# A change to a kernel

A Trainium2 kernel in Tile for eight cores. Each change is traced through the code before it is run; then its result is given, and at the end why.

## The reference

~~~python
import math
import jax, jax.numpy as jnp
from jax import lax
import numpy as np
D_MODEL = 1024
BATCH = 1
SEQ = 1024
DEPTH = 2
N_MIXERS = 2
EXPAND = 2
D_INNER = EXPAND * D_MODEL
CONF_KERNEL = 31
HEADDIM = 64
SSD_HEADS = D_INNER // HEADDIM
SSD_GROUPS = 4
D_STATE = 128
SSD_CONV = 5
CHUNK = 128
SSD_CONV_DIM = D_INNER + 2 * SSD_GROUPS * D_STATE
SSD_IN = D_INNER + SSD_CONV_DIM + 2 * SSD_HEADS
N_CONF_LAYERS = (DEPTH + 1) // 2
N_SSD_LAYERS = DEPTH // 2
EPS = 1e-5
kernel_name = "bidir_conformer_ssd_hybrid"
def rmsnorm(x, w):
    xf = x.astype(jnp.float32)
    y = xf * lax.rsqrt(jnp.mean(xf * xf, axis=-1, keepdims=True) + EPS)
    return (y * w.astype(jnp.float32)).astype(x.dtype)
def layernorm(x, w, b):
    xf = x.astype(jnp.float32)
    mu = jnp.mean(xf, axis=-1, keepdims=True)
    xc = xf - mu
    var = jnp.mean(xc * xc, axis=-1, keepdims=True)
    y = xc * lax.rsqrt(var + EPS)
    return (y * w.astype(jnp.float32) + b.astype(jnp.float32)).astype(x.dtype)
def dwconv_centred(x, w, b):
    width, ch = w.shape
    pad = (width - 1) // 2
    y = lax.conv_general_dilated(
        x, w[:, None, :].astype(x.dtype), window_strides=(1,), padding=[(pad, pad)],
        dimension_numbers=("NWC", "WIO", "NWC"), feature_group_count=ch)
    return y + b.astype(x.dtype)
def conformer_mixer(h, w_in, dw_w, dw_b, ln_w, ln_b, w_out):
    proj = h @ w_in
    v, g, z = jnp.split(proj, 3, axis=-1)
    u = v * jax.nn.sigmoid(g)
    u = dwconv_centred(u, dw_w, dw_b)
    u = layernorm(u, ln_w, ln_b)
    u = jax.nn.silu(u) * jax.nn.silu(z)
    return u @ w_out
def ssd_chunked(x, dt, A, B, C):
    in_dtype = x.dtype
    f32 = jnp.float32
    x, dt, A, B, C = (t.astype(f32) for t in (x, dt, A, B, C))
    b, s, H, P = x.shape
    G, N = B.shape[2], B.shape[3]
    hpg = H // G
    nc = s // CHUNK
    xdt = (x * dt[..., None]).reshape(b, nc, CHUNK, G, hpg, P)
    a = (dt * A).reshape(b, nc, CHUNK, G, hpg)
    a = jnp.transpose(a, (0, 3, 4, 1, 2))
    Bc = B.reshape(b, nc, CHUNK, G, N)
    Cc = C.reshape(b, nc, CHUNK, G, N)
    acs = jnp.cumsum(a, axis=-1)
    diff = acs[..., :, None] - acs[..., None, :]
    mask = jnp.tril(jnp.ones((CHUNK, CHUNK), dtype=bool))
    Lmat = jnp.where(mask, jnp.exp(jnp.where(mask, diff, 0.0)), 0.0)
    CB = jnp.einsum("bclgn,bcsgn->bgcls", Cc, Bc)
    M = CB[:, :, None] * Lmat
    y_diag = jnp.einsum("bghcls,bcsghp->bclghp", M, xdt)
    decay_states = jnp.exp(acs[..., -1:] - acs)
    states = jnp.einsum("bclgn,bghcl,bclghp->bcghpn", Bc, decay_states, xdt)
    chunk_decay = jnp.exp(acs[..., -1])
    def step(hstate, inp):
        dec, st = inp
        return hstate * dec[..., None, None] + st, hstate
    h0 = jnp.zeros((b, G, hpg, P, N), f32)
    _, state_in = lax.scan(step, h0, (jnp.moveaxis(chunk_decay, 3, 0), jnp.moveaxis(states, 1, 0)))
    state_in = jnp.moveaxis(state_in, 0, 1)
    y_off = jnp.einsum("bclgn,bcghpn,bghcl->bclghp", Cc, state_in, jnp.exp(acs))
    y = (y_diag + y_off).reshape(b, s, H, P)
    return y.astype(in_dtype)
def ssd_mixer(h, w_in, conv_w, conv_b, dt_bias, A_log, D_skip, norm_w, w_out):
    b, s, _ = h.shape
    proj = h @ w_in
    z = proj[..., :D_INNER]
    xBC = proj[..., D_INNER:D_INNER + SSD_CONV_DIM]
    dt_raw = proj[..., D_INNER + SSD_CONV_DIM:]
    xBC = jax.nn.silu(dwconv_centred(xBC, conv_w, conv_b))
    xs = xBC[..., :D_INNER].reshape(b, s, SSD_HEADS, HEADDIM)
    Bm = xBC[..., D_INNER:D_INNER + SSD_GROUPS * D_STATE].reshape(b, s, SSD_GROUPS, D_STATE)
    Cm = xBC[..., D_INNER + SSD_GROUPS * D_STATE:].reshape(b, s, SSD_GROUPS, D_STATE)
    dt = jax.nn.softplus(dt_raw.reshape(b, s, 2, SSD_HEADS).astype(jnp.float32)
                         + dt_bias.astype(jnp.float32))
    A = -jnp.exp(A_log.astype(jnp.float32))
    y_fwd = ssd_chunked(xs, dt[:, :, 0], A[0], Bm, Cm)
    flip = lambda t: jnp.flip(t, axis=1)
    y_bwd = flip(ssd_chunked(flip(xs), flip(dt[:, :, 1]), A[1], flip(Bm), flip(Cm)))
    y = y_fwd + y_bwd + xs * D_skip[:, None].astype(xs.dtype)
    y = y.reshape(b, s, D_INNER)
    y = rmsnorm(y * jax.nn.silu(z), norm_w)
    return y @ w_out
def setup_float32(seed: int = 0) -> dict:
    key = jax.random.key(0)
    ks = jax.random.split(key, 20)
    f32 = jnp.float32
    NC, NS = N_CONF_LAYERS, N_SSD_LAYERS
    x = jax.random.normal(ks[0], (BATCH, SEQ, D_MODEL), f32)
    norm_w = 1.0 + 0.02 * jax.random.normal(ks[1], (DEPTH, D_MODEL), f32)
    final_norm_w = 1.0 + 0.02 * jax.random.normal(ks[2], (D_MODEL,), f32)
    cm_w_in = jax.random.normal(ks[3], (NC, D_MODEL, 3 * D_INNER), f32) * D_MODEL ** -0.5
    cm_dw_w = jax.random.normal(ks[4], (NC, CONF_KERNEL, D_INNER), f32) * CONF_KERNEL ** -0.5
    cm_dw_b = 0.02 * jax.random.normal(ks[5], (NC, D_INNER), f32)
    cm_ln_w = 1.0 + 0.02 * jax.random.normal(ks[6], (NC, D_INNER), f32)
    cm_ln_b = 0.02 * jax.random.normal(ks[7], (NC, D_INNER), f32)
    cm_w_out = jax.random.normal(ks[8], (NC, D_INNER, D_MODEL), f32) * D_INNER ** -0.5
    ssd_w_in = jax.random.normal(ks[9], (NS, D_MODEL, SSD_IN), f32) * D_MODEL ** -0.5
    ssd_conv_w = jax.random.normal(ks[10], (NS, SSD_CONV, SSD_CONV_DIM), f32) * SSD_CONV ** -0.5
    ssd_conv_b = 0.02 * jax.random.normal(ks[11], (NS, SSD_CONV_DIM), f32)
    u = jax.random.uniform(ks[12], (NS, 2, SSD_HEADS), f32)
    dt0 = jnp.exp(u * (math.log(0.1) - math.log(0.001)) + math.log(0.001))
    ssd_dt_bias = dt0 + jnp.log(-jnp.expm1(-dt0))
    ssd_A_log = jnp.log(jax.random.uniform(ks[13], (NS, 2, SSD_HEADS), f32, 1.0, 16.0))
    ssd_D = 1.0 + 0.1 * jax.random.normal(ks[14], (NS, SSD_HEADS), f32)
    ssd_norm_w = 1.0 + 0.02 * jax.random.normal(ks[15], (NS, D_INNER), f32)
    ssd_w_out = jax.random.normal(ks[16], (NS, D_INNER, D_MODEL), f32) * D_INNER ** -0.5
    return {"x": x, "norm_w": norm_w, "final_norm_w": final_norm_w,
            "cm_w_in": cm_w_in, "cm_dw_w": cm_dw_w, "cm_dw_b": cm_dw_b,
            "cm_ln_w": cm_ln_w, "cm_ln_b": cm_ln_b, "cm_w_out": cm_w_out,
            "ssd_w_in": ssd_w_in, "ssd_conv_w": ssd_conv_w, "ssd_conv_b": ssd_conv_b,
            "ssd_dt_bias": ssd_dt_bias, "ssd_A_log": ssd_A_log, "ssd_D": ssd_D,
            "ssd_norm_w": ssd_norm_w, "ssd_w_out": ssd_w_out}
def reference_float32(x, norm_w, final_norm_w, cm_w_in, cm_dw_w, cm_dw_b, cm_ln_w, cm_ln_b, cm_w_out,
              ssd_w_in, ssd_conv_w, ssd_conv_b, ssd_dt_bias, ssd_A_log, ssd_D, ssd_norm_w, ssd_w_out):
    h = x
    for i in range(DEPTH):
        hn = rmsnorm(h, norm_w[i])
        j = i // N_MIXERS
        if i % N_MIXERS == 0:
            out = conformer_mixer(hn, cm_w_in[j], cm_dw_w[j], cm_dw_b[j], cm_ln_w[j], cm_ln_b[j], cm_w_out[j])
        else:
            out = ssd_mixer(hn, ssd_w_in[j], ssd_conv_w[j], ssd_conv_b[j], ssd_dt_bias[j], ssd_A_log[j],
                            ssd_D[j], ssd_norm_w[j], ssd_w_out[j])
        h = h + out
    return rmsnorm(h, final_norm_w)
_drawn_inputs = setup_float32
def setup_float32(seed=0):
    import zlib
    import numpy as np
    out = dict(_drawn_inputs(seed))
    spreads = {}
    factors = {'final_norm_w': 2.783,
     'cm_dw_b': 3.303,
     'cm_ln_w': 5.369,
     'cm_ln_b': 6.457,
     'ssd_conv_b': 2.683,
     'ssd_norm_w': 3.952}
    for name, (base, spread) in spreads.items():
        noise = np.random.default_rng([zlib.crc32(name.encode()), seed]).standard_normal(out[name].shape)
        drawn = base * np.exp(spread * noise) if base else spread * noise
        out[name] = __import__('jax').numpy.asarray(drawn.astype(out[name].dtype))
    for name, factor in factors.items():
        out[name] = (out[name] * factor).astype(out[name].dtype)
    return out
def setup_inputs():
    return {k: jnp.asarray(v).astype(jnp.bfloat16) for k, v in setup_float32(0).items()}
def reference(**inputs):
    out = reference_float32(**{k: v.astype(jnp.float32) for k, v in inputs.items()})
    return jax.tree.map(lambda v: v.astype(jnp.bfloat16), out)
~~~

## The kernel

This version passes the check below. Parts that the changes do not touch are left out, as marked.

~~~python
from contextlib import ExitStack
import concourse.bass as bass
from concourse import mybir
from concourse.replica_groups import PhysicalAddress, get_dma_mask_from_physical, logical_to_physical_core_id
BF = mybir.dt.bfloat16
F32 = mybir.dt.float32
ACT = mybir.ActivationFunctionType
ALU = mybir.AluOpType
ENG = mybir.EngineType
G = [list(range(8))]
EPS = 1e-5
def input_shard_spec():
    return {}
def kernel(tc, ins, outs):
    nc = tc.nc
    x = ins["x"][0]
    out = outs[0][0]
    sdma = nc.sync.dma_start
    gdma = nc.gpsimd.dma_start
    with (
        tc.sbuf_pool(name="const", bufs=1) as cp,
        tc.sbuf_pool(name="big", bufs=1) as bp,
        tc.sbuf_pool(name="work", bufs=2) as wp,
        tc.psum_pool(name="psum", bufs=1) as pp,
        tc.tile_pool(name="dram", bufs=1, space=bass.MemoryType.DRAM) as dp,
        ExitStack() as order,
    ):
        def k4(name, shape):
            return bp.tile(shape, BF, name=name, tag="k4", bufs=7)
        def k2(name, shape):
            return bp.tile(shape, BF, name=name, tag="k2", bufs=10)
        def k8(name, shape):
            return bp.tile(shape, BF, name=name, tag="k8", bufs=4)
        def ps_mm(name="mm"):
            return pp.tile([128, 512], F32, name=name, tag="mm", bufs=4)
        def ps_acc(name="acc"):
            return pp.tile([128, 512], F32, name=name, tag="acc", bufs=2)
        def ps_tp(name="tp"):
            return pp.tile([128, 1024], BF, name=name, tag="tp", bufs=2)
# ... lines 40 to 54 left out
        dww = cp.tile([32, 256], BF, name="dww")
        nc.vector.memset(dww[:], 0.0)
        sdma(out=dww[0:31, :], in_=ins["cm_dw_w"][0][:, bass.ds(pid * 256, 256)])
        vec = cp.tile([38, 128], BF, name="vec")
# ... lines 59 to 69 left out
        rowb = cp.tile([128, 5, 4], BF, name="rowb")
# ... lines 71 to 73 left out
        warm = cp.tile([128, 512], BF, name="warm")
        nc.vector.memset(warm[:], 0.5)
        def keep_warm(n):
            ps = pp.tile([128, 512], F32, name="wps", tag="tp", bufs=2)
            for _ in range(n):
                nc.tensor.matmul(ps[:], lhsT=warm[:, 0:128], rhs=warm[:], start=True, stop=True)
        keep_warm(15)
        onesf = cp.tile([128, 128], F32, name="onesf")
        nc.gpsimd.memset(onesf[:], 1.0)
        identf = cp.tile([128, 128], F32, name="identf")
        nc.gpsimd.affine_select(out=identf[:], in_=onesf[:], compare_op=ALU.is_equal, fill=0.0, base=0,
                                pattern=[[-1, 128]], channel_multiplier=1)
        ident = cp.tile([128, 128], BF, name="ident")
        nc.vector.tensor_copy(out=ident[:], in_=identf[:])
        mhalf = cp.tile([128, 8], F32, name="mhalf")
        nc.gpsimd.memset(mhalf[:], -0.5)
        vecn = cp.tile([16, 128], BF, name="vecn")
        gdma(out=vecn[:], in_=ins["norm_w"].rearrange("l (k p) -> (l k) p", p=128))
        onemean = cp.tile([128, 1], BF, name="onemean")
        nc.vector.memset(onemean[:], 1.0 / 2048)
        onesb = cp.tile([128, 128], BF, name="onesb")
        nc.vector.memset(onesb[:], 1.0)
        hid = cp.tile([128, 32], BF, name="hid")
        nc.vector.tensor_tensor(out=hid[:], in0=ident[:, 0:32], in1=ident[:, 32:64], op=ALU.add)
        nc.vector.tensor_tensor(out=hid[:], in0=hid[:], in1=ident[:, 64:96], op=ALU.add)
        nc.vector.tensor_tensor(out=hid[:], in0=hid[:], in1=ident[:, 96:128], op=ALU.add)
        nc.vector.tensor_scalar(out=hid[:], in0=hid[:], scalar1=0.5, scalar2=None, op0=ALU.mult)
        ss = cp.tile([128, 8], F32, name="ss")
        rs = cp.tile([128, 8], F32, name="rs")
        dgx = k2("dgx", [128, 8, 128])
        hnT = [k8(f"hnT{h}", [128, 8, 512]) for h in range(2)]
        def sq_x(i):
            nc.scalar.activation(out=junk[:], in_=xt[i][:, 0, :], func=ACT.Square, accum_out=ss[:, 2 * i:2 * i + 1])
            nc.vector.scalar_tensor_tensor(out=h1[:], in0=xt[i][:, 1, :], scalar=1.0, in1=xt[i][:, 1, :], op0=ALU.mult, op1=ALU.mult,
                                           accum_out=ss[:, 2 * i + 1:2 * i + 2])
        def fin_x(i):
            sl = slice(2 * i, 2 * i + 2)
            nc.vector.tensor_scalar(out=rs[:, sl], in0=ss[:, sl], scalar1=1.0 / 1024, scalar2=EPS, op0=ALU.mult, op1=ALU.add)
            nc.gpsimd.tensor_tensor(out=rs[:, sl], in0=rs[:, sl], in1=mhalf[:, 0:2], op=ALU.pow)
        def dg_x(i):
            for t in (2 * i, 2 * i + 1):
                nc.vector.tensor_scalar(out=dgx[:, t, :], in0=ident[:], scalar1=rs[:, t:t + 1], scalar2=None, op0=ALU.mult)
        junk = wp.tile([128, 1024], BF, name="junk", tag="junk", bufs=1)
        h1 = bp.tile([128, 1024], F32, name="h1")
        def xpose(half):
            for k in range(8):
                ps = ps_mm("tx")
                for t in range(4):
                    i = 4 * half + t
                    nc.tensor.matmul(ps[:, t * 128:(t + 1) * 128], lhsT=xt[i // 2][:, i % 2, k * 128:(k + 1) * 128],
                                     rhs=dgx[:, i, :], start=True, stop=True)
                if k % 2 == 0:
                    nc.vector.tensor_scalar(out=hnT[half][:, k, :], in0=ps[:], scalar1=vn[:, k:k + 1], scalar2=None, op0=ALU.mult)
                else:
                    nc.scalar.activation(out=hnT[half][:, k, :], in_=ps[:], func=ACT.Copy, scale=vn[:, k:k + 1])
        def proj(w, cb, half):
            ps = ps_mm()
            for k in range(8):
                nc.tensor.matmul(ps[:], lhsT=w[:, k, cb * 128:(cb + 1) * 128], rhs=hnT[half][:, k, :], start=(k == 0), stop=(k == 7))
            return ps
        upad = []
        for cb in range(2):
            u = k2(f"upad{cb}", [128, 1056])
            nc.vector.memset(u[:, 0:15], 0.0)
            nc.vector.memset(u[:, 1039:1056], 0.0)
            upad.append(u)
        def glu(cb, half, between=None):
            pv = proj(wv[0], cb, half)
            if between:
                between()
            pg = proj(wv[1], cb, half)
            th = wp.tile([128, 512], BF, name="th", tag="th")
            nc.scalar.activation(out=th[:], in_=pg[:], func=ACT.Tanh, scale=0.5)
            nc.vector.scalar_tensor_tensor(out=upad[cb][:, 15 + half * 512:15 + half * 512 + 512], in0=th[:], scalar=1.0,
                                           in1=pv[:], op0=ALU.add, op1=ALU.mult)
# ... lines 149 to 156 left out
        vn = cp.tile([128, 16], F32, name="vn")
# ... lines 158 to 165 left out
        trile = cp.tile([128, 128], F32, name="trile")
        nc.gpsimd.affine_select(out=trile[:], in_=onesf[:], compare_op=ALU.is_ge, fill=0.0, base=0,
                                pattern=[[1, 128]], channel_multiplier=-1)
        trige = cp.tile([128, 128], F32, name="trige")
        nc.gpsimd.affine_select(out=trige[:], in_=onesf[:], compare_op=ALU.is_ge, fill=0.0, base=0,
                                pattern=[[-1, 128]], channel_multiplier=1)
        mask2 = cp.tile([128, 2, 128], BF, name="mask2")
        nc.gpsimd.tensor_copy(out=mask2[:, 0, :], in_=trile[:])
        nc.gpsimd.tensor_copy(out=mask2[:, 1, :], in_=trige[:])
        lsel = cp.tile([128, 2, 128], BF, name="lsel")
        nc.gpsimd.tensor_scalar(out=lsel[:], in0=mask2[:], scalar1=-1.0, scalar2=1.0, op0=ALU.mult, op1=ALU.add)
        glu(0, 0)
        glu(1, 0, between=lambda: xpose(1))
        vps = ps_tp("vps")
        nc.tensor.transpose(vps[:, 0:38], vec[:], ident[0:38, 0:38])
        vc = cp.tile([128, 38], F32, name="vc")
# ... lines 182 to 186 left out
        dwT = cp.tile([128, 2, 32], BF, name="dwT")
        nc.vector.tensor_copy(out=dwT[:], in_=dps[:, 0:64].rearrange("p (a b) -> p a b", a=2))
        dwst = cp.tile([128, 2, 4, 8], BF, name="dwst")
        for cb in range(2):
            for q in range(4):
                for cg in range(4):
                    nc.gpsimd.tensor_copy(out=dwst[32 * q:32 * q + 32, cb, cg, :], in_=dwT[32 * cg:32 * cg + 32, cb, 8 * q:8 * q + 8])
        wd = bp.tile([128, 2, 32, 32], BF, name="wd", tag="k5", bufs=1)
        for cb in range(2):
            nc.gpsimd.tensor_tensor(
                out=wd[:, cb],
                in0=dwst[:, cb].rearrange("p g i -> p (g i)").unsqueeze(2).broadcast_to([128, 32, 32]),
                in1=hid[:].unsqueeze(1).broadcast_to([128, 32, 32]), op=ALU.mult)
        wo1 = bp.tile([128, 16, 1024], BF, name="wo1", tag="k32", bufs=1)
        wo1src = ins["cm_w_out"][0].rearrange("(k p) n -> p k n", p=128)
        usts = [k8(f"ust{cb}", [128, 4, 1032]) for cb in range(2)]
        uds = [[dp.tile([128, w], BF, name=f"ud{cb}{i}") for i, w in enumerate((527, 529))] for cb in range(2)]
        def bounce(cb, part):
            sdma(out=uds[cb][part][:], in_=upad[cb][:, 527 * part:527 + 529 * part])
        def spread(cb, part):
            for q in range(4):
                e = 527 - 8 * q
                dst, src = (usts[cb][32 * q:32 * q + 32, :, 0:e], uds[cb][0][:, 8 * q:527]) if part == 0 else (
                    usts[cb][32 * q:32 * q + 32, :, e:1032], uds[cb][1][:, 0:1032 - e])
                sdma(out=dst, in_=src.rearrange("(g c) t -> c g t", c=32))
        def wo1_load(c):
            sdma(out=wo1[:, 4 * c:4 * c + 4, :], in_=wo1src[:, 4 * c:4 * c + 4, :])
        xown = bp.tile([128, 1024], BF, name="xown")
        sdma(out=xown[:], in_=x[bass.ds(pid * 128, 128), :])
        win2 = ins["ssd_w_in"][0].rearrange("(k p) n -> p k n", p=128)
        wbc = bp.tile([128, 8, 128], BF, name="wbc")
        wx = bp.tile([128, 8, 256], BF, name="wx")
        wzd = bp.tile([128, 8, 264], BF, name="wzd")
# ... lines 220 to 242 left out
        rowf = cp.tile([128, 20], F32, name="rowf")
        nc.vector.tensor_copy(out=rowf[:], in_=rowb[:].rearrange("p a b -> p (a b)"))
        arow = cp.tile([128, 8], F32, name="arow")
        nc.scalar.activation(out=arow[:], in_=rowf[:, 8:16], func=ACT.Exp)
        nc.vector.tensor_scalar(out=arow[:], in0=arow[:], scalar1=-1.0, scalar2=None, op0=ALU.mult)
        zs = [k2(f"zs{cb}", [128, 8, 128]) for cb in range(2)]
        us = [k2(f"us{cb}", [128, 8, 128]) for cb in range(2)]
        zr = [k2(f"zr{cb}", [128, 8, 128]) for cb in range(2)]
        ur = [k2(f"ur{cb}", [128, 8, 128]) for cb in range(2)]
        dgw = k4("dgw", [128, 16, 128])
        for i in range(16):
            nc.vector.tensor_scalar(out=dgw[:, i, :], in0=ident[:], scalar1=vc[:, i:i + 1], scalar2=None, op0=ALU.mult)
        def zproj(cb, half):
            pz = proj(wv[2], cb, half)
            nc.scalar.activation(out=zs[cb][:, half * 4:half * 4 + 4, :], in_=pz[:].rearrange("p (s t) -> p s t", s=4), func=ACT.Silu)
        def conv31(cb):
            for half in range(2):
                ps = ps_acc("cv")
                for i in range(8):
                    for cg in range(4):
                        nc.tensor.matmul(ps[32 * cg:32 * cg + 32, :], lhsT=wd[:, cb, cg * 8 + i, :],
                                         rhs=usts[cb][:, cg, half * 512 + i:half * 512 + i + 512],
                                         start=(i == 0), stop=(i == 7), tile_position=(0, 32 * cg))
                nc.scalar.activation(out=us[cb][:, half * 4:half * 4 + 4, :], in_=ps[:].rearrange("p (s t) -> p s t", s=4),
                                     func=ACT.Identity, bias=vc[:, 18 + cb:19 + cb])
# ... lines 268 to 271 left out
        conv31(1)
        usq = [k2(f"usq{cb}", [128, 8, 128]) for cb in range(2)]
        stl = cp.tile([128, 8, 4], F32, name="stl")
        str_ = cp.tile([128, 8, 4], F32, name="str_")
        epsr = cp.tile([128, 8, 4], F32, name="epsr")
        nc.vector.memset(epsr[:], 0.0)
        nc.vector.memset(epsr[:].rearrange("p s (c k) -> p (s c) k", k=2)[:, :, 1:2], EPS / 16)
        mrc = cp.tile([128, 128], BF, name="mrc")
# ... lines 280 to 282 left out
        for cb in range(2):
            for half in range(2):
                sl = slice(4 * half, 4 * half + 4)
                nc.vector.tensor_tensor(out=usq[cb][:, sl, :], in0=us[cb][:, sl, :], in1=us[cb][:, sl, :], op=ALU.mult)
        for cb in range(2):
            for j in range(8):
                for kind, src in enumerate((us, usq)):
                    o = 4 * j + 2 * cb + kind
                    nc.tensor.matmul(mps[:, o:o + 1], lhsT=src[cb][:, j, :], rhs=onemean[:], start=True, stop=True)
        nc.vector.tensor_tensor(out=stl[:], in0=mps[:, 0:32].rearrange("p (s t) -> p s t", t=4), in1=epsr[:], op=ALU.add)
        zproj(1, 1)
        keep_warm(2)
        with tc.collective(replica_groups=G, shared_outs=[t[:] for t in zr + ur] + [str_[:]], sems=5) as cc:
            parts = [(zr[0], zs[0]), (ur[0], us[0]), (ur[1], us[1]), (str_, stl), (zr[1], zs[1])]
            def send(i):
                r, m = parts[i]
                return cc.remote_dma_broadcast_einops(r[:], m[:], remote_sem=cc.sems[i], rearrange="R p S t -> S p R t")
            incs = [send(i) for i in range(4)]
            cc.wait_inc(cc.sems[3], incs[3], acquire=[str_[:]])
            lst = cp.tile([128, 4], F32, name="lst")
            nc.vector.reduce_sum(out=lst[:, 0:2], in_=str_[:].rearrange("p r (c k) -> p k (r c)", k=2), axis=mybir.AxisListType.X)
            nc.vector.scalar_tensor_tensor(out=lst[:, 2:3], in0=lst[:, 0:1], scalar=lst[:, 0:1], in1=lst[:, 1:2], op0=ALU.mult, op1=ALU.subtract)
            nc.vector.tensor_scalar(out=lst[:, 2:3], in0=lst[:, 2:3], scalar1=-1.0, scalar2=EPS, op0=ALU.mult, op1=ALU.max)
            nc.gpsimd.tensor_tensor(out=lst[:, 3:4], in0=lst[:, 2:3], in1=mhalf[:, 0:1], op=ALU.pow)
            incs.append(send(4))
            for i in (0, 1, 2, 4):
                cc.wait_inc(cc.sems[i], incs[i], acquire=[parts[i][0][:]])
        dgl = cp.tile([128, 128], BF, name="dgl")
        nc.vector.tensor_scalar(out=dgl[:], in0=ident[:], scalar1=lst[:, 3:4], scalar2=None, op0=ALU.mult)
        nc.vector.scalar_tensor_tensor(out=mrc[:, 0:1], in0=lst[:, 0:1], scalar=-1.0, in1=lst[:, 3:4], op0=ALU.mult, op1=ALU.mult)
        sb2 = ps_mm("sb2")
        nc.tensor.matmul(sb2[:, 0:128], lhsT=onesb[:], rhs=dgl[:], start=True, stop=True)
        rstd = cp.tile([128, 128], BF, name="rstd")
# ... lines 316 to 318 left out
        mrow = cp.tile([128, 128], BF, name="mrow")
# ... lines 320 to 323 left out
        dg = bp.tile([128, 3, 5, 128], BF, name="dg", tag="k5", bufs=1)
        for b in (2, 0, 1):
            for t in range(5):
                col = 21 + 5 * b + t
                nc.gpsimd.tensor_scalar(out=dg[:, b, t, :], in0=ident[:], scalar1=vc[:, col:col + 1], scalar2=None, op0=ALU.mult)
        yts = {}
        def ln_y(cb, q):
            yt = yts[cb, q] = wp.tile([128, 4, 128], BF, name="yt", tag="yt", bufs=4)
            nc.vector.tensor_tensor(out=yt[:], in0=ur[cb][:, 4 * q:4 * q + 4, :], in1=rstd[:].unsqueeze(1).broadcast_to([128, 4, 128]), op=ALU.mult)
        def ln_mm(cb, q):
            sl = slice(4 * q, 4 * q + 4)
            ps = ps_mm("ln")
            for j in range(4):
                s = 2 * (4 * q + j) + cb
                reg = ps[:, j * 128:(j + 1) * 128]
                nc.tensor.matmul(reg, lhsT=dgw[:, s, :], rhs=yts[cb, q][:, j, :], start=True, stop=False)
                nc.tensor.matmul(reg, lhsT=lnr[:, s * 128:(s + 1) * 128], rhs=mrow[:], start=False, stop=True)
            sg = wp.tile([128, 4, 128], BF, name="sg", tag="sg")
            nc.scalar.activation(out=sg[:], in_=ps[:].rearrange("p (a b) -> p a b", a=4), func=ACT.Silu)
            nc.vector.tensor_tensor(out=gT[:, cb, sl, :], in0=sg[:], in1=zr[cb][:, sl, :], op=ALU.mult)
        cq = [(cb, q) for cb in range(2) for q in range(2)]
        for a in cq:
# ... lines 346 to 349 left out
        def wo_mm(n, i):
            cb, r = i // 8, i % 8
            nc.tensor.matmul(po[n][:, 0:256], lhsT=gT[:, cb, r, :], rhs=wo1[:, 2 * r + cb, n * 256:(n + 1) * 256], start=(i == 0), stop=(i == 15))
        h1b = k2("h1b", [128, 1024])
        hs = [k2(f"hs{n}", [128, 2, 2, 128]) for n in range(2)]
        sq = cp.tile([128, 4], F32, name="sq")
        def h1_out(n):
            ns = slice(n * 256, (n + 1) * 256)
            nc.vector.tensor_tensor(out=h1b[:, ns], in0=po[n][:, 0:256], in1=xown[:, ns], op=ALU.add)
            nc.vector.tensor_tensor(out=h1[:, ns], in0=po[n][:, 0:256], in1=xown[:, ns], op=ALU.add)
            nc.scalar.activation(out=junk[:, 0:256], in_=h1[:, ns], func=ACT.Square, accum_out=sq[:, n:n + 1])
        def h1_t(n):
            tp = ps_tp("tph")
            for k in range(2):
                nc.tensor.transpose(tp[:, k * 128:(k + 1) * 128], h1b[:, (2 * n + k) * 128:(2 * n + k + 1) * 128], ident[:])
            nc.vector.tensor_tensor(out=hs[n // 2][:, n % 2], in0=tp[:, 0:256].rearrange("p (k t) -> p k t", k=2),
                                    in1=vn[:, 8 + 2 * n:10 + 2 * n].unsqueeze(2).broadcast_to([128, 2, 128]), op=ALU.mult)
# ... lines 367 to 375 left out
        def hrk(k):
            return hr[k // 4][:, (k % 4) // 2, :, k % 2, :]
        rsall = cp.tile([128, 8, 1], F32, name="rsall")
        rs1 = cp.tile([128, 1], F32, name="rs1")
        jb = [(half, ps_acc("pb")) for half in range(2)]
        def pj(job, n):
            half, ps = job
            for k in (2 * n, 2 * n + 1):
                nc.tensor.matmul(ps[:], lhsT=wbc[:, k, :], rhs=hrk(k)[:, half * 4:half * 4 + 4, :], start=(k == 0), stop=(k == 7))
        with tc.collective(replica_groups=G, shared_outs=[hr[0][:], hr[1][:], rsall[:]], sems=5) as cc:
            def send(n):
                return cc.remote_dma_broadcast_einops(hr[n // 2][:, n % 2], hs[n // 2][:, n % 2], remote_sem=cc.sems[n], repeat="R p k t -> S p R k t")
            incs = [send(n) for n in range(3)]
            cc.wait_inc(cc.sems[0], incs[0], acquire=[hr[0][:, 0]])
            for job in jb:
                pj(job, 0)
            h1_t(3)
            incs.append(send(3))
            rsm = cp.tile([128, 1], F32, name="rsm")
            nc.vector.reduce_sum(out=rsm[:], in_=sq[:], axis=mybir.AxisListType.X)
            nc.vector.tensor_scalar(out=rsm[:], in0=rsm[:], scalar1=1.0 / 1024, scalar2=EPS, op0=ALU.mult, op1=ALU.add)
            nc.gpsimd.tensor_tensor(out=rs1[:], in0=rsm[:], in1=mhalf[:, 0:1], op=ALU.pow)
            n2 = cc.remote_dma_broadcast_einops(rsall[:], rs1[:], remote_sem=cc.sems[4], repeat="R p f -> S p R f")
            for n in range(1, 4):
                cc.wait_inc(cc.sems[n], incs[n], acquire=[hr[n // 2][:, n % 2]])
            cc.wait_inc(cc.sems[4], n2, acquire=[rsall[:]])
        wo2 = bp.tile([128, 16, 1024], BF, name="wo2")
        nc.vector.tensor_copy(out=wo2[:, :, 0:1], in_=rsall[:, 0:1, :].broadcast_to([128, 16, 1]))
        wo2src = ins["ssd_w_out"][0].rearrange("(k p) n -> p k n", p=128)
        fnw = bp.tile([128, 1024], BF, name="fnw")
        DI = bp.tile([128, 4, 128], BF, name="DI")
        for h in range(4):
            nc.vector.tensor_scalar(out=DI[:, h, :], in0=ident[:], scalar1=rowf[:, 16 + h:17 + h], scalar2=None, op0=ALU.mult)
        zg = k4("zg", [128, 8, 256])
        rawx = k4("rawx", [128, 2, 1028])
        rawb = k2("rawb", [128, 1028])
        for b in range(2):
            nc.vector.memset(rawx[:, b, 0:2], 0.0)
# ... lines 414 to 416 left out
        dtr = cp.tile([128, 2, 8, 4], F32, name="dtr")
        def zmm(c, ps, n):
            for k in (2 * n, 2 * n + 1):
                nc.tensor.matmul(ps[:, 0:264], lhsT=hrk(k)[:, c, :], rhs=wzd[:, k, :], start=(k == 0), stop=(k == 7))
        def zout(c, ps):
            nc.vector.scalar_tensor_tensor(out=dtr[:, :, c, :], in0=ps[:, 256:264].rearrange("p (d j) -> p d j", d=2),
                                           scalar=rsall[:, c, :], in1=rowf[:, 0:8].rearrange("p (d j) -> p d j", d=2), op0=ALU.mult, op1=ALU.add)
            nc.scalar.activation(out=zg[:, c, :], in_=ps[:, 0:256], func=ACT.Silu, scale=rsall[:, c, :])
        Rd = [k8(f"Rd{d}", [128, 8, 512]) for d in range(2)]
        drs = [wp.tile([128, 128], BF, name="dr", tag="dr", bufs=8) for t in range(8)]
        for t in range(8):
            nc.vector.tensor_scalar(out=drs[t][:], in0=ident[:], scalar1=rsall[:, t, :], scalar2=None, op0=ALU.mult)
        pz = [ps_mm("pz") for c in range(4)]
        for n in range(3):
# ... lines 431 to 433 left out
            for c in range(4):
                zmm(c, pz[c], n)
        rsb = k2("rsb", [128, 1024])
        def rsrow(half):
            pr = pp.tile([128, 512], F32, name="pr", tag="tp", bufs=2)
            for t in range(4):
                nc.tensor.matmul(pr[:, t * 128:(t + 1) * 128], lhsT=onesb[:], rhs=drs[4 * half + t][:], start=True, stop=True)
            nc.scalar.activation(out=rsb[:, half * 512:(half + 1) * 512], in_=pr[:], func=ACT.Copy)
# ... lines 442 to 452 left out
        dtv = cp.tile([128, 64], F32, name="dtv")
        av = cp.tile([128, 64], F32, name="av")
        def v4(t):
            return t[:].rearrange("p (d c j) -> p d c j", d=2, c=8)
# ... lines 457 to 459 left out
        av16 = cp.tile([128, 64], BF, name="av16")
        nc.vector.tensor_copy(out=av16[:], in_=av[:])
        corder = (3, 4, 2, 5, 1, 6, 0, 7)
        def rgen(c, d, eng):
            o = 32 * d + 4 * c
            eng.tensor_tensor(out=Rd[d][:, c, :].rearrange("p (h l) -> p h l", h=4), in0=mask2[:, d, :].unsqueeze(1).broadcast_to([128, 4, 128]),
                              in1=av16[:, o:o + 4].unsqueeze(2).broadcast_to([128, 4, 128]), op=ALU.mult)
# ... lines 467 to 473 left out
        def xproj(b, half):
            ps = ps_mm("px")
            for k in range(8):
                nc.tensor.matmul(ps[:], lhsT=wx[:, k, b * 128:(b + 1) * 128], rhs=hrk(k)[:, half * 4:half * 4 + 4, :],
                                 start=(k == 0), stop=(k == 7))
            nc.vector.tensor_tensor(out=rawx[:, b, 2 + half * 512:514 + half * 512], in0=ps[:], in1=rsb[:, half * 512:(half + 1) * 512], op=ALU.mult)
        xproj(0, 0)
        pf = ps_mm("pf")
        for d in range(2):
            nc.tensor.matmul(pf[:, 32 * d:32 * d + 32], lhsT=(trile if d == 0 else trige)[:], rhs=av[:, 32 * d:32 * d + 32], start=True, stop=True)
        pt = ps_mm("pt")
        nc.tensor.matmul(pt[:, 0:64], lhsT=onesf[:], rhs=av[:], start=True, stop=True)
        Fc = cp.tile([128, 64], F32, name="Fc")
        nc.vector.tensor_copy(out=Fc[:], in_=pf[:, 0:64])
        wst = cp.tile([128, 64], F32, name="wst")
# ... lines 489 to 491 left out
        dec = cp.tile([128, 64], F32, name="dec")
        nc.scalar.activation(out=dec[:], in_=pt[:, 0:64], func=ACT.Exp)
        expF = cp.tile([128, 64], F32, name="expF")
        nc.scalar.activation(out=expF[:], in_=Fc[:], func=ACT.Exp)
        Es, Xd = {}, {}
        def expo(c):
            pD = ps_mm("pD")
            for d in range(2):
                nc.tensor.matmul(pD[:], lhsT=lsel[:, d, :], rhs=Rd[d][:, c, :], start=(d == 0), stop=(d == 1))
            E = Es[c] = wp.tile([128, 512], BF, name="E", tag="E", bufs=5)
            nc.scalar.activation(out=E[:], in_=pD[:], func=ACT.Exp)
        for c in corder[:4]:
            rgen(c, 0, nc.vector)
            rgen(c, 1, nc.gpsimd)
        bown = k2("bown", [128, 1024])
        for half in range(2):
            ps = ps_acc("cv5")
# ... lines 509 to 514 left out
        late = bp.tile([128, 12, 1024], BF, name="late", tag="k32", bufs=1)
        bcT = k4("bcT", [128, 2, 1024])
        Hin = late[:, 8:12, :].rearrange("p a (b d e) -> p (a b) d e", b=2, d=2)
        Mall = late[:, 0:8, :].rearrange("p c (d h t) -> p c d h t", d=2, h=4)
        for d in range(2):
            nc.gpsimd.memset(Hin[:, 0 if d == 0 else 7, d, :], 0.0)
        with tc.collective(replica_groups=G, shared_outs=[bcT[:]], sems=1, alternate_barrier_sems=True) as cc:
            for arm in tc.SwitchCoreId([ENG.Pool], n=128):
                for to in (arm.logical ^ 1, int(arm.logical)):
                    phys = logical_to_physical_core_id(to, arm.node_id_4)
                    pa = PhysicalAddress.from_phys(phys, node_id=arm.node_id_4)
                    cc.remote_dma(bcT[:, arm.logical % 2, :], bown[:], remote_sem=cc.sems[0], pid=pa.pnc, routing_id=pa.rid,
                                  dma_engine_mask=get_dma_mask_from_physical(arm.pa.phys, phys))
            cc.wait_inc(cc.sems[0], 32, acquire=[bcT[:]])
        for c in corder[4:]:
            rgen(c, 0, nc.vector)
            rgen(c, 1, nc.gpsimd)
        xch = k4("xch", [128, 2, 1024])
        def convx(b, half):
            ps = ps_acc("cv5x")
            for t in range(5):
                nc.tensor.matmul(ps[:], lhsT=dg[:, b, t, :], rhs=rawx[:, b, half * 512 + t:half * 512 + t + 512], start=(t == 0), stop=(t == 4))
            nc.scalar.activation(out=xch[:, b, half * 512:(half + 1) * 512], in_=ps[:], func=ACT.Silu, bias=vc[:, 36 + b:37 + b])
# ... lines 538 to 540 left out
        xtm = k4("xtm", [128, 8, 256])
        btm = k2("btm", [128, 8, 128])
        cbs = k4("cbs", [128, 8, 2, 128])
        xw = [k4(f"xw{d}", [128, 8, 4, 64]) for d in range(2)]
        def cbmm(half):
            pcb = pp.tile([128, 512], F32, name="pcb", tag="tp", bufs=2)
            for i in range(4):
                cs = slice((4 * half + i) * 128, (4 * half + i + 1) * 128)
                nc.tensor.matmul(pcb[:, i * 128:(i + 1) * 128], lhsT=bcT[:, 0, cs], rhs=bcT[:, 1, cs], start=True, stop=True)
            nc.vector.tensor_tensor(out=cbs[:, 4 * half:4 * half + 4], in0=pcb[:].rearrange("p (a t) -> p a t", a=4).unsqueeze(2).broadcast_to([128, 4, 2, 128]),
                                    in1=mask2[:].unsqueeze(1).broadcast_to([128, 4, 2, 128]), op=ALU.mult)
        def mmul(c):
            nc.vector.tensor_tensor(out=Mall[:, c], in0=Es[c][:].rearrange("p (h t) -> p h t", h=4).unsqueeze(1).broadcast_to([128, 2, 4, 128]),
                                    in1=cbs[:, c].unsqueeze(2).broadcast_to([128, 2, 4, 128]), op=ALU.mult)
        def xdtm(c):
            xd = Xd[c] = wp.tile([128, 2, 4, 64], BF, name="xd", tag="xd", bufs=4)
            nc.gpsimd.tensor_tensor(out=xd[:], in0=xtm[:, c, :].rearrange("p (h e) -> p h e", h=4).unsqueeze(1).broadcast_to([128, 2, 4, 64]),
                                    in1=v4(dtv)[:, :, c, :].unsqueeze(3).broadcast_to([128, 2, 4, 64]), op=ALU.mult)
        def xtr(half):
            tpx = pp.tile([128, 1024], BF, name="tpx", tag="mm", bufs=4)
            for i in range(4):
                c = 4 * half + i
                for b in range(2):
                    o = i * 256 + b * 128
                    nc.tensor.transpose(tpx[:, o:o + 128], xch[:, b, c * 128:(c + 1) * 128], ident[:])
            nc.vector.tensor_copy(out=xtm[:, 4 * half:4 * half + 4, :], in_=tpx[:].rearrange("p (c f) -> p c f", c=4))
        def xw_fwd(lo, hi):
            nc.vector.tensor_tensor(out=xw[0][:, lo:hi].rearrange("p c h e -> p (c h) e"), in0=xtm[:, lo:hi, :].rearrange("p c (h e) -> p (c h) e", h=4),
                                    in1=wst[:, 4 * lo:4 * hi].unsqueeze(2).broadcast_to([128, 4 * (hi - lo), 64]), op=ALU.mult)
        def xw_bwd_hi(lo, hi):
            nc.vector.tensor_tensor(out=xw[1][:, lo:hi].rearrange("p c h e -> p (c h) e"), in0=xtm[:, lo:hi, :].rearrange("p c (h e) -> p (c h) e", h=4),
                                    in1=wst[:, 32 + 4 * lo:32 + 4 * hi].unsqueeze(2).broadcast_to([128, 4 * (hi - lo), 64]), op=ALU.mult)
        def xw_bwd(c):
            o = 32 + 4 * c
            nc.gpsimd.tensor_tensor(out=xw[1][:, c], in0=xtm[:, c, :].rearrange("p (h e) -> p h e", h=4),
                                    in1=wst[:, o:o + 4].unsqueeze(2).broadcast_to([128, 4, 64]), op=ALU.mult)
        sbw = [bp.tile([128, 256], BF, name=f"sbw{i}", tag="sbw", bufs=3) for i in range(7)]
        Sps = {}
        def smm(step, d, ps):
            c = step if d == 0 else 7 - step
            nc.tensor.matmul(ps[:, 0:256], lhsT=btm[:, c, :], rhs=xw[d][:, c].rearrange("p h e -> p (h e)"), start=True, stop=True)
        def state(step):
            Sps[step] = ps_mm("sS") if step < 4 else pp.tile([128, 512], F32, name="sS", tag="tp", bufs=2)
            smm(step, 0, Sps[step])
        def state_b(step):
            ps = pp.tile([128, 512], F32, name="sT", tag="tp", bufs=2)
            smm(step, 1, ps)
            dst = Hin[:, 6, 1, :] if step == 0 else sbw[step][:]
            nc.scalar.activation(out=dst, in_=ps[:, 0:256], func=ACT.Copy)
        Dh = {}
        def chain(step, d):
            eng = nc.vector if d == 0 else nc.gpsimd
            c = step if d == 0 else 7 - step
            cn = c + 1 if d == 0 else c - 1
            o = 32 * d + 4 * c
            if step == 0:
                if d == 0:
                    nc.vector.tensor_copy(out=Hin[:, 1, 0, :], in_=Sps[0][:, 0:256])
                return
            dh = wp.tile([128, 256], BF, name=f"dh{d}", tag=f"dh{d}", bufs=1)
            Dh[step, d] = dh
            eng.tensor_tensor(out=dh[:].rearrange("p (h e) -> p h e", h=4), in0=Hin[:, c, d, :].rearrange("p (h e) -> p h e", h=4),
                              in1=dec[:, o:o + 4].unsqueeze(2).broadcast_to([128, 4, 64]), op=ALU.mult)
            if d == 1:
                chain2(step, d)
        def chain2(step, d):
            eng = nc.vector if d == 0 else nc.gpsimd
            cn = step + 1 if d == 0 else 6 - step
            eng.tensor_tensor(out=Hin[:, cn, d, :], in0=Dh[step, d][:], in1=Sps[step][:, 0:256] if d == 0 else sbw[step][:], op=ALU.add)
        ysd = k4("ysd", [128, 8, 2, 128])
        ysum = cp.tile([128, 8], F32, name="ysum")
        Ops, Y2, YG = {}, {}, {}
        SEQ = """X5 B1 T2 T3 f2 i4 S0 S1 S2 S3 H0 h1 B2 g7 k1 h2 B3 X3 E1 k2 h3 W3
               O3 E6 Y3 k3 M1 X2 T4 S4 B4 h4
               O4 D3 E0 W2 Y4 k4 M6 Z3 T5 S5 B5 h5
               O2 D4 F3 E7 W1 Y2 k5 Z4 X1 T6 S6 B6 h6
               O5 D2 F4 X6 Y5 k6 M0 Z2
               O1 D5 F2 X0 Y1 M7 Z5
               O6 D1 F5 X7 Y6 Z1
               O0 D6 F1 Y0 Z6
               O7 D0 F6 Y7 Z0
               D7 F0 Z7 F7"""
        def outp(c):
            cs = slice(c * 128, (c + 1) * 128)
            pyo = ps_mm("pyo")
            nc.tensor.matmul(pyo[:], lhsT=bcT[:, 1, cs], rhs=Hin[:, c].rearrange("p d e -> p (d e)"), start=True, stop=True)
            pyd = ps_acc("pyd")
            Ops[c] = (pyo, pyd)
        def yoff(c):
            yo = Y2[c] = wp.tile([128, 2, 4, 64], BF, name="yo", tag="yo")
            nc.vector.tensor_tensor(out=yo[:], in0=Ops[c][0][:].rearrange("p (d h e) -> p d h e", d=2, h=4),
                                    in1=v4(expF)[:, :, c, :].unsqueeze(3).broadcast_to([128, 2, 4, 64]), op=ALU.mult)
        def ydiag(c):
            pyd = Ops[c][1]
            for h in range(4):
                hs_ = slice(h * 64, (h + 1) * 64)
                nc.tensor.matmul(pyd[:, hs_], lhsT=DI[:, h, :], rhs=xtm[:, c, hs_], start=True, stop=False)
                for d in range(2):
                    nc.tensor.matmul(pyd[:, hs_], lhsT=Mall[:, c, d, h, :], rhs=Xd[c][:, d, h, :], start=False, stop=False)
                for d in range(2):
                    nc.tensor.matmul(pyd[:, hs_], lhsT=ident[:], rhs=Y2[c][:, d, h, :], start=False, stop=(d == 1))
        def yfin(c):
            yg = YG[c] = wp.tile([128, 256], BF, name="yg", tag="yg", bufs=4)
            nc.vector.tensor_tensor(out=yg[:], in0=Ops[c][1][:, 0:256], in1=zg[:, c, :], op=ALU.mult)
        def ytr(c):
            yg = YG[c]
            jk = wp.tile([128, 256], BF, name="jk", tag="jk", bufs=1)
            nc.scalar.activation(out=jk[:], in_=yg[:], func=ACT.Square, accum_out=ysum[:, c:c + 1])
            pyt = ps_tp("pyt")
            for b in range(2):
                nc.tensor.transpose(pyt[:, b * 128:(b + 1) * 128], yg[:, b * 128:(b + 1) * 128], ident[:])
            for b in range(2):
                nc.scalar.activation(out=ysd[:, c, b, :], in_=pyt[:, b * 128:(b + 1) * 128], func=ACT.Copy, scale=snw[:, b:b + 1])
        order.close()
        order.enter_context(tc.manual_schedule(engines=man | {ENG.DVE}))
        tpb = ps_tp("tpb")
        for c in range(8):
            nc.tensor.transpose(tpb[:, c * 128:(c + 1) * 128], bcT[:, 0, c * 128:(c + 1) * 128], ident[:])
        nc.vector.tensor_copy(out=btm[:], in_=tpb[:].rearrange("p (c t) -> p c t", c=8))
        cbmm(0)
        cbmm(1)
        convx(0, 1)
        convx(1, 1)
        convx(0, 0)
        for c in corder[:4]:
            mmul(c)
        xtr(1)
        xw_bwd_hi(6, 8)
        xdtm(4)
        xw_bwd_hi(4, 6)
        convx(1, 0)
        state_b(0)
        state_b(1)
        xtr(0)
        ops = {"S": state, "T": state_b, "E": expo, "X": xdtm, "M": mmul, "O": outp, "Y": yoff, "D": ydiag, "Z": yfin, "F": ytr, "W": xw_bwd,
               "H": lambda i: chain(i, 0), "B": lambda i: chain(i, 1), "f": lambda i: xw_fwd(0, i), "i": lambda i: xw_fwd(2, i), "h": lambda i: chain(i, 0), "k": lambda i: chain2(i, 0), "g": lambda i: xw_fwd(4, i)}
        for op in SEQ.split():
            ops[op[0]](int(op[1]))
        yr = k4("yr", [128, 8, 2, 128])
        ysr = cp.tile([128, 8], F32, name="ysr")
        with tc.collective(replica_groups=G, shared_outs=[yr[:], ysr[:]], sems=2) as cc:
            n0 = cc.remote_dma_broadcast_einops(yr[:], ysd[:], remote_sem=cc.sems[0], rearrange="R p S c t -> S p R c t")
            n1 = cc.remote_dma_broadcast_einops(ysr[:].unsqueeze(2), ysum[:].unsqueeze(2), remote_sem=cc.sems[1], rearrange="R p S t -> S p R t")
            cc.wait_inc(cc.sems[0], n0, acquire=[yr[:]])
            cc.wait_inc(cc.sems[1], n1, acquire=[ysr[:]])
        keep_warm(14)
        yrf = yr[:].rearrange("p r c t -> p (r c) t")
        pieces = [(0, 512), (512, 768), (768, 1024)]
        po = [ps_acc("pq0"), ps_acc("pq1"), ps_mm("pq2")]
        for n, (lo, hi) in enumerate(pieces):
            for s in range(16):
                nc.tensor.matmul(po[n][:, 0:hi - lo], lhsT=yrf[:, s, :], rhs=wo2[:, s, lo:hi], start=(s == 0), stop=(s == 15))
        t2 = cp.tile([128, 4], F32, name="t2")
        nc.vector.reduce_sum(out=t2[:, 0:1], in_=ysr[:], axis=mybir.AxisListType.X)
        nc.vector.tensor_scalar(out=t2[:, 0:1], in0=t2[:, 0:1], scalar1=1.0 / 2048, scalar2=EPS, op0=ALU.mult, op1=ALU.add)
        nc.gpsimd.tensor_tensor(out=t2[:, 1:2], in0=t2[:, 0:1], in1=mhalf[:, 0:1], op=ALU.pow)
        sq3 = cp.tile([128, 4], F32, name="sq3")
        ob = k2("ob", [128, 1024])
        gat = late[:, 0:7, :]
        gst = cp.tile([128, 7, 1], F32, name="gst")
        nc.vector.memset(gst[:], 1.0)
        rso = cp.tile([128, 1], F32, name="rso")
        die, far = slice(0, 3), slice(3, 7)
        def rows_out(n):
            lo, hi = pieces[n]
            nc.vector.scalar_tensor_tensor(out=h1[:, lo:hi], in0=po[n][:, 0:hi - lo], scalar=t2[:, 1:2], in1=h1[:, lo:hi], op0=ALU.mult, op1=ALU.add)
            nc.scalar.activation(out=junk[:, 0:hi - lo], in_=h1[:, lo:hi], func=ACT.Square, accum_out=sq3[:, n:n + 1])
            nc.vector.tensor_tensor(out=ob[:, lo:hi], in0=h1[:, lo:hi], in1=fnw[:, lo:hi], op=ALU.mult)
        def rstd_out():
            nc.vector.tensor_scalar(out=rso[:], in0=sq3[:, 2:3], scalar1=1.0 / 1024, scalar2=sq3[:, 3:4], op0=ALU.mult, op1=ALU.add)
            nc.gpsimd.tensor_tensor(out=rso[:], in0=rso[:], in1=mhalf[:, 0:1], op=ALU.pow)
        def store(r):
            src = ob[:] if r == 0 else gat[:, r - 1, :]
            if r == 0:
                nc.vector.tensor_scalar(out=obs[:], in0=src, scalar1=rso[:], scalar2=None, op0=ALU.mult)
                src = obs[:]
            else:
                nc.vector.tensor_scalar(out=src, in0=src, scalar1=gst[:, r - 1, :], scalar2=None, op0=ALU.mult)
            sdma(out=out[r * 128:(r + 1) * 128, :], in_=src)
        obs = k2("obs", [128, 1024])
        rows_out(0)
        with tc.collective(replica_groups=G, shared_outs=[gat, gst[:]], sems=6) as cc:
            for step in range(4):
                for arm in tc.SwitchCoreId([ENG.Pool], n=128):
                    me = arm.logical % 8
                    peers = [logical_to_physical_core_id(arm.logical - me + r, arm.node_id_4) for r in range(8)]
                    masks = [get_dma_mask_from_physical(p, peers[0]) for p in peers]
                    bits = [sum(masks[r].bit_count() for r in g) for g in (range(1, 4), range(4, 8))]
                    to = PhysicalAddress.from_phys(peers[0], node_id=arm.node_id_4)
                    g = int(me > 3)
                    def put(dst, src, k):
                        cc.remote_dma(dst, src, remote_sem=cc.sems[2 * k + g], pid=to.pnc, routing_id=to.rid, dma_engine_mask=masks[me])
                    if me == 0:
                        if step == 0:
                            cc.wait_entry_barrier(synchronizes=[gat, gst[:]])
                        elif step > 1:
                            sl = (die, far)[step - 2]
                            for k in (0, 2):
                                cc.wait_inc(cc.sems[2 * k + step - 2], bits[step - 2], acquire=[gat[:, sl, (k // 2) * 512:(k // 2) * 512 + 512]])
                            cc.wait_inc(cc.sems[step], bits[step - 2], acquire=[gst[:, sl]])
                    elif step == 0:
                        put(gat[:, me - 1, 0:512], ob[:, 0:512], 0)
                    elif step == 1:
                        put(gat[:, me - 1, 512:1024], ob[:, 512:1024], 2)
                    elif step == 2:
                        put(gst[:, me - 1, :], rso[:], 1)
                if step == 0:
                    rows_out(1)
                    nc.vector.tensor_tensor(out=sq3[:, 3:4], in0=sq3[:, 0:1], in1=sq3[:, 1:2], op=ALU.add)
                    nc.vector.tensor_scalar(out=sq3[:, 3:4], in0=sq3[:, 3:4], scalar1=1.0 / 1024, scalar2=EPS, op0=ALU.mult, op1=ALU.add)
                    rows_out(2)
                elif step == 1:
                    rstd_out()
                    store(0)
                elif step == 2:
                    for r in range(1, 4):
                        store(r)
                else:
                    for r in range(4, 8):
                        store(r)
~~~

## The check

Each version is built for the chip and then run in the instruction-level simulator with its race detector on. The run must end, and the outputs must be finite and agree with the reference within bounds. A version can fail by a data race, a semaphore race, a deadlock, NaN or inf, wrong values, a read of memory that it has not written, or a refusal by the build. The simulator fills memory that was never written with NaN and refuses most reads of bytes that still belong to an earlier tile. Tile gives a tile its slot at its first write; tiles of one tag take their slots in the order in which the code first writes them, while other ready work may be reordered; a deadlock over slots is found when the kernel is built.

## Change 1, to the kernel above

~~~diff
--- before.py
+++ after.py
@@ -695,10 +695,8 @@
         nc.vector.tensor_scalar(out=t2[:, 0:1], in0=t2[:, 0:1], scalar1=1.0 / 2048, scalar2=EPS, op0=ALU.mult, op1=ALU.add)
         nc.gpsimd.tensor_tensor(out=t2[:, 1:2], in0=t2[:, 0:1], in1=mhalf[:, 0:1], op=ALU.pow)
         sq3 = cp.tile([128, 4], F32, name="sq3")
-        ob = k2("ob", [128, 1024])
-        gat = late[:, 0:7, :]
-        gst = cp.tile([128, 7, 1], F32, name="gst")
-        nc.vector.memset(gst[:], 1.0)
+        ob = k2("ob", [128, 1026])
+        gat = late[:].rearrange("p a f -> p (a f)")[:, 0:7 * 1026].rearrange("p (r f) -> p r f", f=1026)
         rso = cp.tile([128, 1], F32, name="rso")
         die, far = slice(0, 3), slice(3, 7)
         def rows_out(n):
@@ -708,19 +706,20 @@
             nc.vector.tensor_tensor(out=ob[:, lo:hi], in0=h1[:, lo:hi], in1=fnw[:, lo:hi], op=ALU.mult)
         def rstd_out():
             nc.vector.tensor_scalar(out=rso[:], in0=sq3[:, 2:3], scalar1=1.0 / 1024, scalar2=sq3[:, 3:4], op0=ALU.mult, op1=ALU.add)
-            nc.gpsimd.tensor_tensor(out=rso[:], in0=rso[:], in1=mhalf[:, 0:1], op=ALU.pow)
+            nc.gpsimd.tensor_tensor(out=ob[:, 1024:1026].bitcast(F32), in0=rso[:], in1=mhalf[:, 0:1], op=ALU.pow)
         def store(r):
-            src = ob[:] if r == 0 else gat[:, r - 1, :]
+            full = ob[:] if r == 0 else gat[:, r - 1, :]
+            src, sc = full[:, 0:1024], full[:, 1024:1026].bitcast(F32)
             if r == 0:
-                nc.vector.tensor_scalar(out=obs[:], in0=src, scalar1=rso[:], scalar2=None, op0=ALU.mult)
+                nc.vector.tensor_scalar(out=obs[:], in0=src, scalar1=sc, scalar2=None, op0=ALU.mult)
                 src = obs[:]
             else:
-                nc.vector.tensor_scalar(out=src, in0=src, scalar1=gst[:, r - 1, :], scalar2=None, op0=ALU.mult)
+                nc.vector.tensor_scalar(out=src, in0=src, scalar1=sc, scalar2=None, op0=ALU.mult)
             sdma(out=out[r * 128:(r + 1) * 128, :], in_=src)
         obs = k2("obs", [128, 1024])
         rows_out(0)
-        with tc.collective(replica_groups=G, shared_outs=[gat, gst[:]], sems=6) as cc:
-            for step in range(4):
+        with tc.collective(replica_groups=G, shared_outs=[gat], sems=4) as cc:
+            for step in range(3):
                 for arm in tc.SwitchCoreId([ENG.Pool], n=128):
                     me = arm.logical % 8
                     peers = [logical_to_physical_core_id(arm.logical - me + r, arm.node_id_4) for r in range(8)]
@@ -732,27 +731,23 @@
                         cc.remote_dma(dst, src, remote_sem=cc.sems[2 * k + g], pid=to.pnc, routing_id=to.rid, dma_engine_mask=masks[me])
                     if me == 0:
                         if step == 0:
-                            cc.wait_entry_barrier(synchronizes=[gat, gst[:]])
-                        elif step > 1:
-                            sl = (die, far)[step - 2]
-                            for k in (0, 2):
-                                cc.wait_inc(cc.sems[2 * k + step - 2], bits[step - 2], acquire=[gat[:, sl, (k // 2) * 512:(k // 2) * 512 + 512]])
-                            cc.wait_inc(cc.sems[step], bits[step - 2], acquire=[gst[:, sl]])
+                            cc.wait_entry_barrier(synchronizes=[gat])
+                        else:
+                            sl = (die, far)[step - 1]
+                            for k in (0, 1):
+                                cc.wait_inc(cc.sems[2 * k + step - 1], bits[step - 1], acquire=[gat[:, sl, 0:512] if k == 0 else gat[:, sl, 512:1026]])
                     elif step == 0:
                         put(gat[:, me - 1, 0:512], ob[:, 0:512], 0)
                     elif step == 1:
-                        put(gat[:, me - 1, 512:1024], ob[:, 512:1024], 2)
-                    elif step == 2:
-                        put(gst[:, me - 1, :], rso[:], 1)
+                        put(gat[:, me - 1, 512:1026].bitcast(F32), ob[:, 512:1026].bitcast(F32), 1)
                 if step == 0:
                     rows_out(1)
                     nc.vector.tensor_tensor(out=sq3[:, 3:4], in0=sq3[:, 0:1], in1=sq3[:, 1:2], op=ALU.add)
                     nc.vector.tensor_scalar(out=sq3[:, 3:4], in0=sq3[:, 3:4], scalar1=1.0 / 1024, scalar2=EPS, op0=ALU.mult, op1=ALU.add)
                     rows_out(2)
-                elif step == 1:
                     rstd_out()
                     store(0)
-                elif step == 2:
+                elif step == 1:
                     for r in range(1, 4):
                         store(r)
                 else:
~~~

### Trace

1. The diff, hunk by hunk.
 - `ob` grows from [128, 1024] to [128, 1026] BF, tag k2. `gat` changes from `late[:, 0:7, :]` to seven rows of 1026 in the flattened `late`. `gst` and its memset go.
 - `rstd_out` makes Pool write the result into `ob[:, 1024:1026].bitcast(F32)` instead of `rso`.
 - `store(r)` takes its scalar from the last two columns of `ob` or of a `gat` row.
 - The collective has `shared_outs=[gat]`, four semaphores instead of six, and three steps instead of four.
 - Core 0's waits are renumbered. The second put carries columns 512:1026 as F32. The third put is gone.
 - `rstd_out()` and `store(0)` move into step 0, and the remaining stores move one step earlier.

2. Space and geometry. `late` is [128, 12, 1024], 12288 elements per partition. `gat` covers 7 × 1026 = 7182 of them, inside the tile. Rows 0 to 6 of `gat` start at 0, 1026, 2052, 3078, 4104, 5130 and 6156. For k2, `ob` needs 2052 bytes, and `upad` of the same tag is [128, 1056] BF, 2112 bytes. The slot is as large as the largest tile of its tag, so nothing grows.

3. What does `gat` now overlap? `Mall` is `late[:, 0:8, :]`, elements 0 to 8191, and `Hin` begins at 8192. The old `gat` ended at 7168. The new one takes elements 7168 to 7181, the first 14 of `Mall[:, 7]`. Could a remote write land there while core 0 still reads them? The reader is `ydiag(7)`, "D7" in the last line of `SEQ`, on the tensor engine. The region is declared in `shared_outs=[gat]` and `cc.wait_entry_barrier(synchronizes=[gat])`, with the same enlarged view, so the barrier covers those 14 elements. Moreover, `D7` precedes `F7`, which makes `ysd` and `ysum`; these go through the earlier collective before any `po` exists. `Hin` is untouched.

4. Are the F32 views legal? Columns 1024:1026 of `ob` start at byte 2048, a multiple of 4. A `gat` row starts at 2052·r bytes, also a multiple of 4, so the scalar at 2052·r + 2048 is aligned; for r = 6 that is 14360. The put's slice 512:1026 has 514 BF elements, 257 F32, starting at 2052·r + 1024, aligned. The Trainium skill's SBUF page asks for a start at a multiple of the element size; all of these meet it. The strides 12288 and 1026 in BF elements are even, so the bitcast divides them. Pool's operands `rso`, `mhalf` and `ob` are all in SBUF. Source and destination of the DMA are both F32, so there is no cast.

5. Who writes the scalar before it is read? On each core `rows_out(0..2)` fill `ob[:, 0:1024]`. `rstd_out` then has the vector engine write `rso[:]` from `sq3[:, 2:3]` and `sq3[:, 3:4]`. `rows_out(2)` writes the former, and the `sq3` lines between `rows_out(1)` and `rows_out(2)` write the latter. Pool raises it to -0.5 into `ob[:, 1024:1026]`. `store(0)` and the step 1 put follow in the code. Both touch the same tile `ob`, so the dependences are tracked on it. The step 0 put reads only `ob[:, 0:512]`, written by `rows_out(0)`, whose piece is (0, 512).

6. Semaphores. A put uses `cc.sems[2 * k + g]` with k in {0, 1} and g = `int(me > 3)`: cores 1 to 3 use 0 and 2, cores 4 to 7 use 1 and 3. Core 0 waits on `2 * k + step - 1`. Step 1 gives 0 and 2 with `bits[0]`, and step 2 gives 1 and 3 with `bits[1]`. `bits[0]` sums masks 1 to 3 and `bits[1]` masks 4 to 7, matching the three and four senders. Each semaphore takes one put per sender and one wait for the full sum, so no partial count satisfies it. All indices lie below 4. The removed `gst` waits left together with their puts.

7. Acquired bytes. For k = 0 the acquire is `gat[:, sl, 0:512]`, for k = 1 `gat[:, sl, 512:1026]`. Together they cover whole rows, scalar included. At step 1 `store(1..3)` read rows 0 to 2 while cores 4 to 7 may still be writing rows 3 to 6; row 2 ends at element 3078, where row 3 begins. Disjoint. At step 2 `store(4..7)` read rows 3 to 6 after the far waits.

8. Does the in-place product damage its scalar? `out=src` covers columns 0:1024 and `sc` covers 1024:1026 of the same row, with the next row beginning after. No overlap.

9. The removed memset is the sharper question. Every core runs `store(1..7)`, but only core 0 receives. On cores 1 to 7 `gst` used to be 1.0; now `sc` is leftover `late` data read as F32. Was it written? The scalars lie at elements 1024, 2050, 3076, 4102, 5128, 6154 and 7180. All are in `Mall`, the last in `Mall[:, 7]`. `mmul` runs for 3, 4, 2, 5 before `SEQ`, and `SEQ` holds M1, M6, M0 and M7: all eight rows, each of 2 × 4 × 128 = 1024 elements. So every byte is written, under the same tile.

10. Could such a scalar be NaN or inf? Two BF16 values form one F32 whose upper half is the second value, so its exponent is that of a `Mall` value. `Mall` is `Es[c]` times `cbs`. `ydiag` uses those very values as matmul weights in the result that comes out finite, so the exponent is not all ones. The leftover product is of two such moderate numbers, finite in BF16. These rows on cores 1 to 7 were leftovers of `Mall` before the change as well, so they cannot be the compared result; the seven-row gather exists only on core 0.

11. Order and deadlock. Core 0's Pool goes through the barrier, the pow, the step 1 waits, the step 2 waits. Other cores' Pool goes through put 0, the pow, put 1. A sender's pow needs only local vector work, and core 0's vector work in step 0 needs no `gat`. `store(0)` in step 0 needs the Pool pow, which follows core 0's entry barrier and no remote data. No cycle appears. Both puts only read `ob`, and `store(0)` writes `obs`, so a DMA still in flight loses no source bytes.

12. Values on core 0. Row r - 1 of `gat` receives `h1·fnw` from core r and that core's own rstd in F32, unchanged in precision since the bits travel as F32. `rso` itself is now only the base of the power, and nothing reads it as the scale. The store writes rows r·128 onward, as intended.

13. Weighing. The riskiest new access is the scalar read from `gat` on cores that receive nothing; it closes with the `mmul` of all eight chunks, M7 included. The overlap with `Mall[:, 7]` closes with `shared_outs=[gat]`. What remains is unseen behaviour of the collective helper with the bitcast view. The forecast is a pass.

Verdict before the run: it passes the check (chance of passing: 88 in 100).

### Result

The version passed the check.

## Why change 1 passed

A near version produced NaN or inf:

~~~text
concourse.bass_interp.WorkerFailure: Worker process crashed during simulation: 2 (exit code 1), 8 (exit code 1)
Worker 2 raised bass_rust.NonfiniteError: ob_2090 has 2 nan elements, 0.0030398832684824903%
(The other workers' errors are in this exception's `raised`, and on stderr.)
~~~

From that version to this one:

~~~diff
--- before.py
+++ after.py
@@ -740,5 +740,5 @@
                         put(gat[:, me - 1, 0:512], ob[:, 0:512], 0)
                     elif step == 1:
-                        put(gat[:, me - 1, 512:1026], ob[:, 512:1026], 1)
+                        put(gat[:, me - 1, 512:1026].bitcast(F32), ob[:, 512:1026].bitcast(F32), 1)
                 if step == 0:
                     rows_out(1)
~~~

The easiest place to break was the second put, which now carries 512 BF products and one F32 scale per row. The near version sent `ob[:, 512:1026]` as BF. That view holds 128 × 514 = 65792 elements, and 2/65792 is the message's 0.0030398832684824903%, so the refused operand is this put's source.

In a BF view the scale, written through `ob[:, 1024:1026].bitcast(F32)`, appears as two numbers. Its upper half carries the sign, the exponent and the leading mantissa bits of a moderate rstd. Its lower half is arbitrary mantissa bits, which can have the BF exponent field all ones. The message names no column, but the passing run sends the same bytes and its outputs are finite. A NaN product, or a NaN upper half, would have reached them, so the two NaN elements are such lower halves, in column 1024.

The passing line sends `ob[:, 512:1026].bitcast(F32)`: 257 F32 values per row. The scale is read as itself, and each pair of products takes its F32 exponent from a finite BF value, so it is finite too. `store` splits the row the same way: BF in 0:1024, F32 in 1024:1026.

The deciding rule, that an operand is tested for NaN in the dtype of the view through which it is read, follows from the message's element count and from the repair, which changes only the dtype of the view; the layout comes from the code. Both views name the same bytes and neither casts, so the near version likely copies correctly on the chip (not run).

The trace in hindsight. The forecast was right, but the trace missed the nearest danger: steps 4 and 12 accept the F32 put for alignment and "no cast", never asking what a BF view of the scale would show. Step 13 ranks leftover `gat` scalars riskiest.

Step 3, "before any `po` exists": `wo_mm` already uses an earlier `po`; the later list is meant.

Step 11, "Core 0's Pool goes through the barrier, the pow, the step 1 waits": `cc.wait_inc` holds no engine by default; later accesses to the acquired `gat` wait, and the join pads the other arms. The same step's "only local vector work" leaves out the `nc.scalar.activation` Square that writes `sq3`; it is local too, so the conclusion stands.

Step 10's "finite in BF16" is a guess about sizes; the pass settles it for these inputs. The pass also settles step 13's doubt about the bitcast view in the collective.

To carry over. When an F32 scalar is packed into the tail of a BF row and sent with it, check the dtype under which each transfer and reader views those bytes, because the simulator can find NaN in half of a finite F32.
